# A change to a kernel

A Trainium2 kernel in Tile. Each change is traced through the code before it is run; then its result is given, and at the end why.

## The inputs

From the reference program:

~~~python
D_MODEL = 2048
BATCH = 1
SEQ = 256
DEPTH = 1
P_DIM = 256
EPS = 1e-6
NEG = -1e30
BRANCH_WIDTH = 2048
N_BRANCH = 3
A_INNER = BRANCH_WIDTH
A_HEAD_DIM = 64
A_HEADS = A_INNER // A_HEAD_DIM
A_GROUPS = 8
A_STATE = 128
A_CONV = 4
A_CONV_CH = A_INNER + 2 * A_GROUPS * A_STATE
A_CHUNK = 128
B_HEADS = 16
B_KV_HEADS = 4
B_HEAD_DIM = BRANCH_WIDTH // B_HEADS
B_KV_DIM = B_KV_HEADS * B_HEAD_DIM
CMP_LEN = 32
CMP_STRIDE = 16
CMP_HIDDEN = 256
SEL_LEN = 64
SEL_TOPK = 16
SEL_LOCAL = 2
WINDOW = 512
Q_BLOCK = 128
C_HEADS = 8
C_HEAD_DIM = BRANCH_WIDTH // C_HEADS
C_CHUNK = 128
ROPE_BASE = 10000.0
IN_SIZES = (
    A_INNER, A_INNER, A_GROUPS * A_STATE, A_GROUPS * A_STATE, A_HEADS,
    BRANCH_WIDTH, B_KV_DIM, B_KV_DIM, B_KV_DIM, B_KV_DIM, B_KV_DIM, B_KV_DIM, 3 * B_HEADS, BRANCH_WIDTH,
    BRANCH_WIDTH, BRANCH_WIDTH, BRANCH_WIDTH, BRANCH_WIDTH,
    N_BRANCH * D_MODEL,
)
IN_DIM = sum(IN_SIZES)
kernel_name = 'hybrid_ssd_nsa_retention_block'
~~~

The reference program's inputs, by name, type and shape:

~~~text
x: float32 [1, 256, 2048]
p: float32 [1, 1, 256, 256]
norm_pre: float32 [1, 2048]
norm_post: float32 [1, 2048]
w_in: float32 [1, 2048, 27728]
conv_w: float32 [1, 4, 4096]
conv_b: float32 [1, 4096]
dt_bias: float32 [1, 32]
a_log: float32 [1, 32]
d_skip: float32 [1, 32]
ssm_norm: float32 [1, 2048]
cmp_pe: float32 [1, 2, 32, 128]
cmp_w1: float32 [1, 2, 4096, 256]
cmp_w2: float32 [1, 2, 256, 128]
ret_norm: float32 [1, 2048]
w_branch: float32 [1, 3, 2048, 2048]
w_out: float32 [1, 2048, 2048]
ple_proj: float32 [1, 256, 2048]
ple_gate: float32 [1, 2048, 2048]
ple_norm: float32 [1, 2048]
~~~

## The kernel

This version passes the check below. Parts that the changes do not touch are left out, as marked.

~~~python
from contextlib import ExitStack
import numpy as np
import concourse.bass as bass
import concourse.tile as tile
from concourse import mybir
F32 = mybir.dt.float32
F32R = mybir.dt.float32r
AF = mybir.ActivationFunctionType
ALU = mybir.AluOpType
AX = mybir.AxisListType
P = 128
D = 2048
KT = D // P
T = 256
EPS = 1e-6
NEG = -1e30
CH = 512
OFF = dict(xa=0, za=2048, ba=4096, ca=5120, dta=6144, q=6176, kc=8224, vc=8736, ks=9248, vs=9760,
           kw=10272, vw=10784, gb=11296, zb=11344, qc=13392, kcc=15440, vcc=17488, zc=19536, gm=21584)
def plan():
    s = []
    def add(kind, n):
        s.extend(((kind, n), j) for j in range(4))
    def mix(a, b):
        for j in range(4):
            s.append((a, j))
            s.append((b, j))
    for kind, cnt in (("ba", 2), ("ca", 2), ("xa", 4), ("za", 4)):
        for n in range(cnt):
            add(kind, n)
            if kind == "ba" and n == 0:
                s.append((("sm", 0), 0))
    add("gmA", 0)
    for n in range(4):
        if n < 3:
            add("gmA", n + 1)
        add("wA", n)
    add("kc", 0)
    add("vc", 0)
    mix(("ks", 0), ("cmp", 0))
    mix(("vs", 0), ("cmp", 1))
    add("kw", 0)
    add("vw", 0)
    for n in range(4):
        add("q", n)
        add("zb", n)
    add("gmB", 0)
    add("qc", 0)
    for n in range(4):
        if n < 3:
            add("gmB", n + 1)
        add("wB", n)
    for n in range(4):
        if n:
            add("qc", n)
        add("kcc", n)
        add("vcc", n)
    for n in range(4):
        add("zc", n)
    for n in range(4):
        add("gmC", n)
    for n in range(4):
        add("wC", n)
    for n in range(4):
        add("wo", n)
    s.append((("pp", 0), 0))
    s.append((("pp", 0), 1))
    for n in range(4):
        add("pg", n)
    return s
class K:
    pass
def build(ctx, tc, I, out, LA=3, SA=2, HB=4, WARM=9):
    nc = tc.nc
    ST = plan()
    NP = len(ST)
    SM = ST.index((("sm", 0), 0))
    const = ctx.enter_context(tc.tile_pool(name="const", bufs=1))
    big = ctx.enter_context(tc.tile_pool(name="big", bufs=1))
    stream = ctx.enter_context(tc.tile_pool(name="stream", bufs=1))
    work = ctx.enter_context(tc.tile_pool(name="work", bufs=1))
    psum = ctx.enter_context(tc.tile_pool(name="psum", bufs=1, space=bass.MemoryType.PSUM))
    _n = [0]
    def nm(x):
        _n[0] += 1
        return f"{x}_{_n[0]}"
    def W(tag, shape, bufs=2, dt=F32):
        return work.tile(shape, dt, name=nm(tag), tag=tag, bufs=bufs)
    def BIG(tag, shape, dt=F32):
        return big.tile(shape, dt, name=nm(tag), tag=tag, bufs=1)
    def PS(tag, shape, bufs):
        return psum.tile(shape, F32, name=nm(tag), tag=tag, bufs=bufs)
    def mmbank():
        return PS("mm", [P, CH], 4)
    def tpbank(shape):
        return PS("tp", shape, 2)
    def bgbank(shape):
        return PS("bg", shape, 2)
    nodep = mybir.DependencyInfo(mybir.DependencyClass.NoSync, mybir.DependencyReason.DATA)
    class Chain:
        def __init__(self):
            self.last = None
        def mm(self, o, lhsT, rhs, start, stop):
            i = nc.tensor.matmul(o, lhsT, rhs, start=start, stop=stop)
            ins = getattr(i, "ins", i)
            if self.last is not None:
                tc.add_manual_dep(ins, self.last, nodep, reason="accumulation groups of a bank in order")
            self.last = ins.name
    def mm1(o, lhsT, rhs):
        nc.tensor.matmul(o, lhsT, rhs, start=True, stop=True)
    cst = const.tile([P, I["cst"].shape[1]], F32, name="cst")
    vec = const.tile([P, I["vec"].shape[1]], F32, name="vec")
    npre = const.tile([P, KT], F32, name="npre")
    nc.scalar.dma_start(npre, I["npre"])
    CP = K()
    o = 0
    for n, shp in CST:
        w = int(np.prod(shp))
        ap = cst[:, o:o + w]
        if len(shp) == 2:
            ap = ap.rearrange("p (a b) -> p a b", a=shp[0])
        setattr(CP, n, ap)
        o += w
    V = K()
    o = 0
    for n, shp in VEC:
        w = int(np.prod(shp))
        ap = vec[:, o:o + w]
        if len(shp) == 2:
            ap = ap.rearrange("p (a b) -> p a b", a=shp[0])
        elif len(shp) == 3:
            ap = ap.rearrange("p (a b c) -> p a b c", a=shp[0], b=shp[1])
        setattr(V, n, ap)
        o += w
    ident = CP.ident
    mhalf = const.tile([P, 1], F32, name="mhalf")
    nc.vector.memset(mhalf, -0.5)
    ones = const.tile([P, 1], F32, name="ones")
    nc.vector.memset(ones, 1.0)
    ld = const.tile([P, 1], F32, name="ld")
    nc.scalar.activation(ld, ones, AF.Copy)
    def rsqrt(dst, src, n):
        w = src.shape[-1]
        t = W("rs", [P, w], 2)
        nc.vector.tensor_scalar(t, src, 1.0 / n, EPS, ALU.mult, ALU.add)
        nc.gpsimd.tensor_tensor(out=dst, in0=t, in1=mhalf.to_broadcast([P, w]), op=ALU.pow)
    def tr(dst, src, k=P):
        nc.tensor.transpose(dst, src, ident[0:k, 0:k])
    raw = {}
    spl = {}
    def load(s):
        if ST[s][0][0] == "sm":
            raw[s] = stream.tile([P, KT, 80], F32, name=nm("raw"), tag="raw", bufs=3)
            nc.sync.dma_start(raw[s], I["ws"])
            return
        raw[s] = stream.tile([P, 4 * CH], F32, name=nm("raw"), tag="raw", bufs=3)
        if s < 4:
            return
        nc.sync.dma_start(raw[s], I["wst"][s if s < SM else s - 1])
    def split(s):
        if ST[s][0][0] == "sm":
            hi, lo = BIG("mg", [P, 2, KT, 80], F32R), None
            hi, lo = hi[:, 0], hi[:, 1]
            nc.scalar.activation(hi, raw[s], AF.Copy)
            nc.vector.tensor_sub(lo, raw[s], hi.bitcast(F32))
            spl[s] = (hi, lo)
            del raw[s]
            return
        hs, ls = [], []
        for h in range(2):
            hi = stream.tile([P, 2 * CH], F32R, name=nm("hi"), tag="hi", bufs=HB)
            lo = stream.tile([P, 2 * CH], F32R, name=nm("lo"), tag="lo", bufs=HB)
            hs.append(hi)
            ls.append(lo)
            if s >= 4:
                r = raw[s][:, h * 2 * CH:(h + 1) * 2 * CH]
                nc.scalar.activation(hi, r, AF.Copy)
                nc.vector.tensor_sub(lo, r, hi.bitcast(F32))
        spl[s] = (hs, ls)
        if s >= 4:
            del raw[s]
    xh = BIG("xh", [P, KT, T], F32R)
    xl = BIG("xl", [P, KT, T], F32R)
    xtr = BIG("yh", [P, KT, T])
    xsq = BIG("yl", [P, KT, T])
    ssq = BIG("y", [P, 2, T])
    wz = W("u1", [P, CH], 2, mybir.dt.bfloat16)
    nc.vector.memset(wz, 0.0)
    wps = bgbank([P, CH])
    for i in range(WARM):
        nc.tensor.matmul(wps, wz[:, 0:P], wz, start=True, stop=True)
    def first(q):
        load(q)
        step = 1 if q == 0 else 2
        for k in range(0, 4, step):
            kk = slice(4 * q + k, 4 * q + k + step)
            nc.sync.dma_start(xtr[:, kk, :], I["xT"][:, kk, :])
            nc.sync.dma_start(raw[q][:, k * CH:(k + step) * CH], I["wst"][q][:, k * CH:(k + step) * CH])
    def first_split(q):
        split(q)
        hs, ls = spl[q]
        for k in range(4):
            kk = 4 * q + k
            nc.scalar.activation(xh[:, kk, :], xtr[:, kk, :], AF.Copy, scale=npre[:, kk:kk + 1])
            nc.vector.scalar_tensor_tensor(xl[:, kk, :], xtr[:, kk, :], npre[:, kk:kk + 1], xh[:, kk, :].bitcast(F32),
                                           ALU.mult, ALU.subtract)
            r = raw[q][:, k * CH:(k + 1) * CH]
            hi = hs[k // 2][:, (k % 2) * CH:(k % 2 + 1) * CH]
            nc.scalar.activation(hi, r, AF.Copy)
            nc.vector.tensor_sub(ls[k // 2][:, (k % 2) * CH:(k % 2 + 1) * CH], r, hi.bitcast(F32))
        del raw[q]
    rstd = const.tile([P, 2], F32, name="rstd")
    rsc = const.tile([P, 2], F32, name="rsc")
    qsc = const.tile([P, 2, 8], F32, name="qsc")
    ksc = const.tile([P, 2, 8], F32, name="ksc")
    selr = const.tile([P, 32], F32R, name="selr")
    def stats():
        for k in range(0, KT, 2):
            nc.scalar.activation(xsq[:, k:k + 2, :], xtr[:, k:k + 2, :], AF.Square)
            if k == 0:
                continue
            nc.gpsimd.tensor_tensor(out=ssq, in0=xsq[:, 0:2, :] if k == 2 else ssq, in1=xsq[:, k:k + 2, :], op=ALU.add)
        ps = bgbank([P, 2])
        ch = Chain()
        for t in range(2):
            for i in range(2):
                ch.mm(ps[:, t:t + 1], ssq[:, i, t * P:(t + 1) * P], ones, i == 0, i == 1)
        rsqrt(rstd, ps, D)
        nc.vector.tensor_scalar_mul(rsc, rstd, 128.0 ** -0.5)
        for t in range(2):
            nc.vector.tensor_scalar_mul(qsc[:, t, :], CP.xi[:, t, :], rk[t])
            nc.vector.tensor_scalar_mul(ksc[:, t, :], CP.gneg[:, t, :], rk[t])
        nc.scalar.activation(selr, CP.sel, AF.Copy)
    rk = [rstd[:, t:t + 1] for t in range(2)]
    sg = const.tile([P, 2, 48], F32, name="sg")
    dt = const.tile([P, 2, 32], F32, name="dt")
    a = const.tile([P, 2, 2, 32], F32, name="a")
    acs = const.tile([P, 2, 32], F32, name="acs")
    acsT = const.tile([P, 2, P], F32R, name="acsT")
    nc.vector.memset(acsT.bitcast(F32), 0.0)
    dend = const.tile([P, 32], F32, name="dend")
    eacs = const.tile([P, 32], F32, name="eacs")
    def small(wsh, wsl):
        ps = mmbank()
        for k in range(KT):
            for i, (x_, w_) in enumerate(((xh, wsh), (xh, wsl), (xl, wsh))):
                nc.tensor.matmul(ps[0:80, 0:T], w_[:, k, :], x_[:, k, :], start=(k == 0 and i == 0),
                                 stop=(k == KT - 1 and i == 2))
        sT = W("u1", [80, T], 2)
        nc.scalar.activation(sT, ps[0:80, 0:T], AF.Copy)
        pst = tpbank([P, 2, 80])
        for t in range(2):
            tr(pst[:, t, :], sT[:, t * P:(t + 1) * P], 80)
        pss = [pst[:, t, :] for t in range(2)]
        v = W("dtv", [P, 2, 32], 1)
        for t in range(2):
            nc.vector.scalar_tensor_tensor(v[:, t, :], pss[t][:, 0:32], rk[t], V.dtb, ALU.mult, ALU.add)
            nc.scalar.activation(sg[:, t, :], pss[t][:, 32:80], AF.Sigmoid, scale=rk[t])
# ... lines 259 to 276 left out
        for t in range(2):
            for i in range(2):
                nc.vector.scalar_tensor_tensor(a[:, t, i, :], ea, -1.0, dt[:, t, :], ALU.mult, ALU.mult)
        ps = bgbank([P, 3, 32])
        mm1(ps[:, 0, :], CP.tri, a[:, 0, 0, :])
        mm1(ps[:, 1, :], CP.tri, a[:, 1, 0, :])
# ... lines 283 to 285 left out
        nc.scalar.activation(eacs, ps[:, 1, :], AF.Exp)
        psT = bgbank([64, 2, P])
        for c in range(2):
            mm1(psT[:, c, :], a[:, c].rearrange("p i h -> p (i h)"), CP.tri)
        nc.scalar.activation(acsT[0:64], psT, AF.Copy)
        nc.vector.tensor_tensor(out=acsT[32:64], in0=psT[32:64], in1=acsT[32:64].bitcast(F32), op=ALU.subtract)
    S = K()
    S.ev = {}
    def evac_raw(ps, scale):
        r = W("ev", [P, CH], 4)
        nc.scalar.activation(r, ps, AF.Copy, scale=scale)
        return r
    def to_T(rows, pair):
        tp = tpbank([P, 2, T])
        for jj in range(2):
            for t in range(2):
                c0 = (2 * pair + jj) * P
                tr(tp[:, jj, t * P:(t + 1) * P], rows[t][:, c0:c0 + P])
        return tp
# ... lines 305 to 317 left out
    def bg_ba(n):
        if n == 0:
            S.BC = BIG("yl", [P, 16, T])
            S.misc = BIG("mg", [P, 2, D])
            S.y = BIG("y", [P, 2, D])
        conv([S.ev["ba", n, t] for t in range(2)], 16 + 4 * n, lambda pr: S.BC[:, 4 * n + 2 * pr:4 * n + 2 * pr + 2, :])
        tp = tpbank([P, 4, P])
        for g in range(4):
            tr(tp[:, g, :], S.BC[:, 4 * n + g, 0:P])
        S.Bn = S.misc[:, 1, 0:1024].rearrange("p (g n) -> p g n", g=8)
        nc.scalar.activation(S.Bn[:, 4 * n:4 * n + 4, :], tp, AF.Copy)
    def bg_ca(n):
        conv([S.ev["ca", n, t] for t in range(2)], 24 + 4 * n,
             lambda pr: S.BC[:, 8 + 4 * n + 2 * pr:8 + 4 * n + 2 * pr + 2, :])
        S.CB = S.misc[:, 0, :].rearrange("p (c g l) -> p c g l", c=2, g=8)
        for c in range(2):
            csl = slice(c * P, (c + 1) * P)
            ps = bgbank([P, 4, P])
            for g in range(4):
                mm1(ps[:, g, :], S.BC[:, 4 * n + g, csl], S.BC[:, 8 + 4 * n + g, csl])
            nc.vector.tensor_tensor(out=S.CB[:, c, 4 * n:4 * n + 4, :], in0=ps,
                                    in1=CP.tri.unsqueeze(1).to_broadcast([P, 4, P]), op=ALU.mult)
    def bg_xa(n):
        xs = [W("u2", [P, 2, T], 2) for _ in range(2)]
        conv([S.ev["xa", n, t] for t in range(2)], 4 * n, lambda pr: xs[pr])
        hsl = slice(8 * n, 8 * n + 8)
        ysl = slice(n * CH, (n + 1) * CH)
        def bc(v):
            return v.unsqueeze(2).to_broadcast([P, 8, 64])
        xdt = []
        for c in range(2):
# ... lines 349 to 354 left out
            nc.vector.tensor_tensor(out=S.y[:, c, ysl].rearrange("p (h d) -> p h d", h=8), in0=tph,
                                    in1=bc(V.dsk[:, hsl]), op=ALU.mult)
            xdt.append(xd)
        xe = W("u3", [P, 8, 64], 4)
        nc.gpsimd.tensor_tensor(out=xe, in0=xdt[0], in1=bc(dend[:, hsl]), op=ALU.mult)
        st = bgbank([P, CH])
        for gi in range(2):
            mm1(st[:, gi * 256:(gi + 1) * 256], S.Bn[:, 2 * n + gi, :],
                xe.rearrange("p h d -> p (h d)")[:, gi * 256:(gi + 1) * 256])
        sts = W("u3", [P, CH], 4)
        nc.scalar.activation(sts, st, AF.Copy)
        yd = [bgbank([P, CH]) for _ in range(2)]
        for gi in range(2):
            g = 2 * n + gi
            M = [W("u5", [P, 4, P], 2) for _ in range(2)]
# ... lines 370 to 385 left out
        for c in range(2):
            nc.vector.tensor_tensor(out=S.y[:, c, ysl], in0=yd[c], in1=S.y[:, c, ysl], op=ALU.add)
        yo = bgbank([P, CH])
        for gi in range(2):
            mm1(yo[:, gi * 256:(gi + 1) * 256], S.BC[:, 8 + 2 * n + gi, P:2 * P], sts[:, gi * 256:(gi + 1) * 256])
        tmp = W("u6", [P, 8, 64], 2)
        nc.vector.tensor_tensor(out=tmp, in0=yo.rearrange("p (h d) -> p h d", h=8), in1=bc(eacs[:, hsl]), op=ALU.mult)
        nc.gpsimd.tensor_tensor(out=S.y[:, 1, ysl], in0=S.y[:, 1, ysl], in1=tmp.rearrange("p h d -> p (h d)"),
                                op=ALU.add)
    def ev_z(ps, n, t):
        sz = W("ev", [P, CH], 4)
        nc.scalar.activation(sz, ps, AF.Silu, scale=rk[t])
        ysl = S.y[:, t, n * CH:(n + 1) * CH]
        nc.vector.tensor_tensor(out=ysl, in0=ysl, in1=sz, op=ALU.mult)
    def put_T(tp, hi, lo, ct, gain):
        if gain is None:
            nc.scalar.activation(hi[:, ct:ct + 2, :], tp, AF.Copy)
            nc.vector.tensor_tensor(out=lo[:, ct:ct + 2, :], in0=tp, in1=hi[:, ct:ct + 2, :].bitcast(F32),
                                    op=ALU.subtract)
        else:
            for jj in range(2):
                c = ct + jj
                nc.scalar.activation(hi[:, c, :], tp[:, jj, :], AF.Copy, scale=gain[:, c:c + 1])
                nc.vector.scalar_tensor_tensor(lo[:, c, :], tp[:, jj, :], gain[:, c:c + 1], hi[:, c, :].bitcast(F32),
                                               ALU.mult, ALU.subtract)
    def bg_z(n, gain):
        if n == 0:
            S.yh = BIG("yh", [P, KT, T], F32R)
            S.yl = BIG("yl", [P, KT, T], F32R)
        for pr in range(2):
            tp = to_T([S.y[:, t, n * CH:(n + 1) * CH] for t in range(2)], pr)
            put_T(tp, S.yh, S.yl, 4 * n + 2 * pr, gain)
    def bg_zb(n):
        for pr in range(2):
            tp = to_T([S.ev["zb", n, t] for t in range(2)], pr)
            sl = slice(4 * n + 2 * pr, 4 * n + 2 * pr + 2)
            nc.vector.tensor_tensor(out=S.y[:, sl, :], in0=S.y[:, sl, :], in1=tp, op=ALU.mult)
        if n < 3:
            return
        S.yh = BIG("yh", [P, KT, T], F32R)
        S.yl = BIG("yl", [P, KT, T], F32R)
        for c in range(0, KT, 2):
            nc.scalar.activation(S.yh[:, c:c + 2, :], S.y[:, c:c + 2, :], AF.Copy)
            nc.vector.tensor_tensor(out=S.yl[:, c:c + 2, :], in0=S.y[:, c:c + 2, :],
                                    in1=S.yh[:, c:c + 2, :].bitcast(F32), op=ALU.subtract)
    def bg_za(n):
        if n == 0:
            S.ssA = W("ssA", [P, 2, 4], 1)
        for t in range(2):
            jk = W("u6", [P, CH], 2)
            nc.scalar.activation(jk, S.y[:, t, n * CH:(n + 1) * CH], AF.Square, accum_out=S.ssA[:, t, n:n + 1])
        bg_z(n, V.ssm)
        if n == 3:
            s2 = W("s2", [P, 2], 1)
            nc.vector.tensor_reduce(s2, S.ssA, AX.X, ALU.add)
            S.rA = const.tile([P, 2], F32, name="rA")
            rsqrt(S.rA, s2, D)
    def bg_k(kind):
        rows = [S.ev[kind, 0, t] for t in range(2)]
        if kind == "ks":
            S.k2 = BIG("yh", [P, 2, 4, 2, 272], F32R)
        for pr in range(2):
            tp = to_T(rows, pr)
            if kind in ("kc", "vc"):
                if pr == 0:
                    S.kcT = W("gate", [P, 4, T], 1)
                nc.scalar.activation(S.kcT[:, 2 * pr:2 * pr + 2, :], tp, AF.Copy)
            else:
                sl = slice(2 * pr, 2 * pr + 2)
                c0 = 0 if kind == "ks" else P
                hi, lo = (S.k2[:, i, sl, :, c0:c0 + P] for i in range(2))
                tpv = tp.rearrange("p g (c n) -> p g c n", c=2)
# ... lines 458 to 481 left out
    def bg_cmpout(i, ps):
        cs = W("u4", [P, 256], 2)
        nc.scalar.activation(cs[0:120, :], ps[0:120, 0:256], AF.Copy)
        hp = bgbank([P, 2, P])
        for kt in range(2):
            mm1(hp[:, kt, :], cs[0:120, kt * P:(kt + 1) * P], S.sid[0:120, :])
        hid = W("u5", [P, 2, P], 2)
        nc.scalar.activation(hid, hp, AF.Silu)
        op = bgbank([P, 4, P])
        ch = Chain()
        if i == 0:
            for kt in range(2):
                ch.mm(op[:, 0, :], S.w2[:, 0, kt, :], hid[:, kt, :], kt == 0, kt == 1)
            src = op[:, 0, :].rearrange("p (g n) -> p g n", g=4)[:, :, 0:16]
            hi, lo = (S.k2[:, i, :, 0, 256:272] for i in range(2))
            nc.scalar.activation(hi, src, AF.Copy)
            nc.vector.tensor_tensor(out=lo, in0=src, in1=hi.bitcast(F32), op=ALU.subtract)
            return
        h8 = []
        for kt in range(2):
            src = hid[:, kt, :].rearrange("p (g n) -> p g n", g=4)[:, :, 0:16]
            h8.append(W("u4", [P, 4, 8, 16], 2))
            nc.vector.tensor_copy(h8[kt], src.unsqueeze(2).to_broadcast([P, 4, 8, 16]))
        for g in range(4):
            for kt in range(2):
                ch.mm(op[:, g, :], h8[kt][:, g].rearrange("p r n -> p (r n)"), S.w2[:, 1, kt, :], kt == 0, kt == 1)
        S.vc2 = W("vc2", [P, 2, 4, P], 1, F32R)
        nc.scalar.activation(S.vc2[:, 0], op, AF.Copy)
        nc.vector.tensor_tensor(out=S.vc2[:, 1], in0=op, in1=S.vc2[:, 0].bitcast(F32), op=ALU.subtract)
        S.bd = [W("bd", [P, 4, P], 2, F32R) for _ in range(2)]
        for bd in S.bd:
            nc.gpsimd.memset(bd.bitcast(F32), 0.0)
# ... lines 514 to 589 left out
        def mix(t, prs, pcT):
            tsl = slice(t * P, (t + 1) * P)
            ob = bgbank([P, 4, P])
            och = Chain()
            for b in range(2):
                for kt in range(t + 1):
                    tp = tpbank([P, 4, P])
                    for r in range(4):
                        tr(tp[:, r, :], prs[r][:, b, kt * P:(kt + 1) * P])
                    ph = W("u1", [P, 4, P], 2, F32R)
                    pl = W("u2", [P, 4, P], 2, F32R)
                    nc.scalar.activation(ph, tp, AF.Copy)
                    nc.vector.tensor_tensor(out=pl, in0=tp, in1=ph.bitcast(F32), op=ALU.subtract)
                    for i, (a_, b_) in enumerate(((0, ph), (0, pl), (1, ph))):
                        och.mm(ob, S.v2[:, a_, b, kt, g * P:(g + 1) * P], b_, b == 0 and kt == 0 and i == 0, False)
            for i in range(2):
                och.mm(ob, S.vc2[:, i, g, :], pcT, False, i == 1)
            nc.scalar.activation(S.y[:, 4 * g:4 * g + 4, tsl], ob, AF.Copy)
# ... lines 608 to 611 left out
    def ev_rot(ps, kind, n, t):
# ... lines 613 to 617 left out
        for h in range(2):
            sc_ = tab[:, t, 2 * n + h:2 * n + h + 1]
            for dst, cs in ((t1, CP.cos), (t2, CP.sin)):
                nc.vector.scalar_tensor_tensor(dst[:, h], psv[:, h], sc_,
                                               cs[:, t, :].unsqueeze(1).to_broadcast([P, 2, P]), ALU.mult, ALU.mult)
        nc.gpsimd.tensor_tensor(out=rot[:, :, 0, :], in0=t1[:, :, 0, :], in1=t2[:, :, 1, :], op=ALU.subtract)
        nc.gpsimd.tensor_tensor(out=rot[:, :, 1, :], in0=t2[:, :, 0, :], in1=t1[:, :, 1, :], op=ALU.add)
        return rot
    def bg_vcc(n):
        if n == 0:
            S.y = BIG("y", [P, 2, D])
        for h in range(2):
            hd = 2 * n + h
            tt = []
            for kind in ("qc", "kcc"):
                rows = [S.ev[kind, n, t].rearrange("p h e d -> p (h e d)") for t in range(2)]
                tp = to_T(rows, h)
                x_ = W("u4" if kind == "qc" else "u5", [P, 2, T], 2)
                nc.scalar.activation(x_, tp, AF.Copy)
                tt.append(x_)
            qT, kT = tt
            sp = bgbank([P, 3, P])
            ch = Chain()
            for c in range(2):
                for d in range(2):
                    ch.mm(sp[:, 0:2, :] if c == 0 else sp[:, 2, :], kT[:, d, c * P:(c + 1) * P], qT[:, d, c * P:], d == 0,
                          d == 1)
            Sm = W("u6", [P, 3, P], 2)
# ... lines 646 to 650 left out
            nc.vector.tensor_tensor(out=S2[:, 1], in0=Sm, in1=S2[:, 0].bitcast(F32), op=ALU.subtract)
            v = [[x_[:, h * 256:(h + 1) * 256] for x_ in S.ev["vcc", n, t]] for t in range(2)]
            ob = bgbank([P, 2, 256])
            ch = Chain()
            for c, j, t in ((0, 0, 0), (1, 1, 0), (1, 2, 1)):
                for i, (a_, b_) in enumerate(((0, 0), (0, 1), (1, 0))):
                    ch.mm(ob[:, c, :], S2[:, a_, j, :], v[t][b_], i == 0 and t == 0, i == 2 and t == c)
            st6 = W("st6", [P, 2, 6], 2)
            mv = W("mv", [P, 2, 2], 2)
            rs = W("rs2", [P, 2], 2)
            for c in range(2):
                nc.vector.bn_stats(st6[:, c, :], ob[:, c, :])
                nc.vector.bn_aggr(mv[:, c, :], st6[:, c, :])
            rsqrt(rs, mv[:, :, 1], 1)
            for c in range(2):
                nc.vector.tensor_scalar(S.y[:, c, hd * 256:(hd + 1) * 256], ob[:, c, :], mv[:, c, 0:1], rs[:, c:c + 1],
                                        ALU.subtract, ALU.mult)
    def ev_w(ps, br, n, t):
        sl = slice(n * CH, (n + 1) * CH)
        g = S.gate[n][t]
        if br == "A":
            if n == 0 and t == 0:
                S.mg = BIG("mg", [P, 2, D])
            nc.vector.scalar_tensor_tensor(S.mg[:, t, sl], ps, S.rA[:, t:t + 1], g, ALU.mult, ALU.mult)
        else:
            tmp = W("u6", [P, CH], 2)
            nc.vector.tensor_tensor(out=tmp, in0=ps, in1=g, op=ALU.mult)
            nc.gpsimd.tensor_tensor(out=S.mg[:, t, sl], in0=S.mg[:, t, sl], in1=tmp, op=ALU.add)
    def ev_gm(ps, br, n, t):
        if t == 0:
            if n == 0:
                S.gate = {}
            if br == "C":
                if n == 0:
                    S.gC = BIG("y", [P, 2, D])
                S.gate[n] = [S.gC[:, i, n * CH:(n + 1) * CH] for i in range(2)]
            else:
                g = W("gate", [P, 2, CH], 1) if n % 2 else None
                S.gate[n] = [g[:, i, :] if g is not None else W("ev", [P, CH], 4) for i in range(2)]
        nc.scalar.activation(S.gate[n][t], ps, AF.Sigmoid, scale=rk[t])
    def bg_wC(n):
        if n == 0:
            S.mh = BIG("xh", [P, KT, T], F32R)
            S.ml = BIG("xl", [P, KT, T], F32R)
        for pr in range(2):
            tp = to_T([S.mg[:, t, n * CH:(n + 1) * CH] for t in range(2)], pr)
            put_T(tp, S.mh, S.ml, 4 * n + 2 * pr, None)
    def ev_wo(ps, n, t):
        if n == 0 and t == 0:
            S.x1 = BIG("mg", [P, 2, D])
            S.xr = BIG("y", [P, 2, D])
            for tt in range(2):
                nc.sync.dma_start(S.xr[:, tt, :], I["xn"][tt])
            S.gn = []
            for m in range(4):
                S.gn.append(W("u3", [P, CH], 4))
                nc.sync.dma_start(S.gn[m], I["npost"][:, m * CH:(m + 1) * CH])
            S.pT = W("u1", [P, 2, T], 2)
            nc.sync.dma_start(S.pT, I["pT"])
            S.ph = W("u4", [P, 2, T], 2, F32R)
            S.pl = W("u4", [P, 2, T], 2, F32R)
# ... lines 712 to 721 left out
        jk = W("u6", [P, CH], 2)
        nc.scalar.activation(jk, ps, AF.Square, accum_out=S.ss1[:, t, n:n + 1])
        nc.vector.tensor_tensor(out=S.x1[:, t, sl], in0=ps, in1=S.gn[n], op=ALU.mult)
        if n == 3:
            if t == 0:
                S.x1h = BIG("yh", [P, KT, T], F32R)
                S.x1l = BIG("yl", [P, KT, T], F32R)
            fin_x1(t)
    def tot(ss, t, dst):
        s = W("tot", [P, 1], 2)
        nc.vector.tensor_reduce(s, ss[:, t, :], AX.X, ALU.add)
        rsqrt(dst[:, t:t + 1], s, D)
    def fin_x1(t):
        tot(S.ss1, t, S.r1)
# ... lines 736 to 746 left out
        for n in range(4):
            sl = slice(n * CH, (n + 1) * CH)
            jk = W("u6", [P, CH], 2)
            nc.scalar.activation(jk, S.x1[:, t, sl], AF.Square, accum_out=S.ss2[:, t, n:n + 1])
        tot(S.ss2, t, S.r2)
    def mm_pp(j, hs, ls):
        if j == 0:
            S.e = BIG("xh", [P, 2, D])
            S.ge = S.e
        S.pn = BIG("xl", [P, D])
        nc.sync.dma_start(S.pn, I["plen"])
        for nn in range(2):
            n = 2 * j + nn
            for t in range(2):
                ps = mmbank()
                tsl = slice(t * P, (t + 1) * P)
                for k in range(2):
                    wh = hs[nn][:, k * CH:(k + 1) * CH]
                    wl = ls[nn][:, k * CH:(k + 1) * CH]
                    for i, (x_, w_) in enumerate(((S.ph, wh), (S.ph, wl), (S.pl, wh))):
                        nc.tensor.matmul(ps, x_[:, k, tsl], w_, start=(k == 0 and i == 0), stop=(k == 1 and i == 2))
                nc.scalar.activation(S.e[:, t, n * CH:(n + 1) * CH], ps, AF.Copy)
    def ev_pg(ps, n, t, half=None):
        c0, w = (n * CH, CH) if half is None else (n * CH + half * 256, 256)
        sl = slice(c0, c0 + w)
        g = W("ev", [P, w], 4)
        nc.scalar.activation(g, ps, AF.Sigmoid, scale=S.r2[:, t:t + 1])
        nc.vector.tensor_tensor(out=g, in0=g, in1=S.e[:, t, sl], op=ALU.mult)
        jk = W("u6", [P, w], 2)
        col = n if half is None else n + half
        nc.scalar.activation(jk, g, AF.Square, accum_out=S.ss3[:, t, col:col + 1])
        nc.vector.tensor_tensor(out=S.ge[:, t, sl], in0=g, in1=S.pn[:, sl], op=ALU.mult)
        if n < 3 or half == 0:
            return
        tot(S.ss3, t, S.r3)
        ot = out[t * P:(t + 1) * P]
        for c0, c1 in ((1408, 1728), (1728, 2048)):
            nc.scalar.activation(S.ge[:, t, c0:c1], S.ge[:, t, c0:c1], AF.Copy, scale=S.r3[:, t:t + 1])
            nc.gpsimd.tensor_tensor(out=S.ge[:, t, c0:c1], in0=S.ge[:, t, c0:c1], in1=S.x1[:, t, c0:c1], op=ALU.add)
        for c0, c1 in ((0, 704), (704, 1408)):
            nc.vector.scalar_tensor_tensor(S.ge[:, t, c0:c1], S.ge[:, t, c0:c1], S.r3[:, t:t + 1], S.x1[:, t, c0:c1],
                                           ALU.mult, ALU.add)
            nc.sync.dma_start(ot[:, c0:c1], S.ge[:, t, c0:c1])
        nc.scalar.dma_start(ot[:, 1408:2048], S.ge[:, t, 1408:2048])
    def evac(ch, ps, t):
        kind, n = ch
        if kind in ("ba", "ca", "xa", "kc", "vc", "ks", "kw"):
            S.ev[kind, n, t] = evac_raw(ps, rk[t])
        elif kind == "vcc":
            hi, lo = (W("ev", [P, CH], 4, F32R) for _ in range(2))
            nc.scalar.activation(hi, ps, AF.Copy, scale=rk[t])
            nc.vector.scalar_tensor_tensor(lo, ps, rk[t], hi.bitcast(F32), ALU.mult, ALU.subtract)
            S.ev[kind, n, t] = hi, lo
        elif kind == "q":
            S.ev[kind, n, t] = evac_raw(ps, rsc[:, t:t + 1])
        elif kind in ("vs", "vw"):
            if kind == "vs" and t == 0:
                S.v2 = BIG("yl", [P, 2, 2, 2, CH], F32R)
            b = 0 if kind == "vs" else 1
            hi = S.v2[:, 0, b, t, :]
            nc.scalar.activation(hi, ps, AF.Copy, scale=rk[t])
            nc.vector.scalar_tensor_tensor(S.v2[:, 1, b, t, :], ps, rk[t], hi.bitcast(F32), ALU.mult, ALU.subtract)
        elif kind in ("qc", "kcc"):
            S.ev[kind, n, t] = ev_rot(ps, kind, n, t)
        elif kind == "zb":
            S.ev[kind, n, t] = W("ev", [P, CH], 4)
            nc.scalar.activation(S.ev[kind, n, t], ps, AF.Silu, scale=rk[t])
        elif kind in ("za", "zc"):
            ev_z(ps, n, t)
        elif kind[:2] == "gm":
            ev_gm(ps, kind[2], n, t)
        elif kind in ("wA", "wB", "wC"):
            ev_w(ps, kind[1], n, t)
        elif kind == "wo":
            ev_wo(ps, n, t)
        elif kind == "pg":
            ev_pg(ps, n, t)
    def after(ch):
        kind, n = ch
        f = {"ba": lambda: bg_ba(n), "ca": lambda: bg_ca(n), "xa": lambda: bg_xa(n), "za": lambda: bg_za(n),
             "kc": lambda: bg_cmpin(0), "vc": lambda: bg_cmpin(1), "ks": lambda: bg_k("ks"), "kw": lambda: bg_k("kw"),
             "q": lambda: bg_q(n), "zb": lambda: bg_zb(n), "vcc": lambda: bg_vcc(n),
             "zc": lambda: bg_z(n, V.ret), "wC": lambda: bg_wC(n)}.get(kind)
        if f:
            f()
    def lhs(kind):
        if kind in ("wA", "wB", "wC"):
            return S.yh, S.yl
        if kind == "wo":
            return S.mh, S.ml
        if kind == "pg":
            return S.x1h, S.x1l
        return xh, xl
    acc = {}
    def mm_part(ch, j, t, hs, ls, half=None):
        H, L = lhs(ch[0])
        key = (ch, t, half)
        if j == 0:
            acc[key] = mmbank() if half is None else bgbank([P, 256])
        ps = acc[key]
        tsl = slice(t * P, (t + 1) * P)
        c0, c1 = (0, CH) if half is None else (half * 256, half * 256 + 256)
        for k in range(4):
            wh, wl = (w[k // 2][:, (k % 2) * CH + c0:(k % 2) * CH + c1] for w in (hs, ls))
            kk = 4 * j + k
            nc.tensor.matmul(ps, H[:, kk, tsl], wh, start=(kk == 0), stop=False)
            nc.tensor.matmul(ps, H[:, kk, tsl], wl, start=False, stop=False)
            nc.tensor.matmul(ps, L[:, kk, tsl], wh, start=False, stop=(kk == KT - 1))
        if j == 3:
            if half is None:
                evac(ch, ps, t)
            else:
                ev_pg(ps, ch[1], t, half)
            del acc[key]
    cacc = {}
    def mm_cmp(i, j, hs, ls):
        if j == 0:
            cacc[i] = bgbank([P, CH])
        ps = cacc[i]
        for l8 in range(8):
            l = 8 * j + l8
            for q, w_ in enumerate((hs, ls)):
                nc.tensor.matmul(ps[0:120, 0:256], S.blk[i][:, l, :], w_[l8 // 4][:, (l8 % 4) * 256:(l8 % 4 + 1) * 256],
                                 start=(l == 0 and q == 0), stop=(l == 31 and q == 1))
        if j == 3:
            bg_cmpout(i, ps)
    for q in range(4):
        first(q)
    nc.sync.dma_start(cst, I["cst"])
    nc.sync.dma_start(vec, I["vec"])
    done = [4, 4]
    pend = []
    def ahead(s):
        while done[0] <= min(s + LA, NP - 1):
            load(done[0])
            done[0] += 1
            while done[1] <= min(s + SA, done[0] - 1):
                split(done[1])
                done[1] += 1
        while done[1] <= min(s + SA, NP - 1):
            split(done[1])
            done[1] += 1
    def flush():
        while pend:
            after(pend.pop(0))
    s = 0
    while s < NP:
        ch, j = ST[s]
        two = (ch == ("wo", 3) and j == 2) or (ch == ("pg", 0) and j == 0) or (ch == ("pg", 3) and j == 2)
        if s < 4:
            first_split(s)
            if s == 1:
                stats()
        ahead(s)
        if ch[0] == "cmp":
            flush()
            mm_cmp(ch[1], j, *spl[s])
        elif ch[0] == "sm":
            flush()
            small(*spl[s])
        elif ch[0] == "pp":
            mm_pp(j, *spl[s])
        elif two:
            ahead(s + 1)
            with tc.manual_schedule(engines={nc.tensor.engine}) if ch == ("pg", 3) else ExitStack():
                for t, half in ((0, None), (1, 0), (1, 1)) if ch == ("pg", 3) else ((0, None), (1, None)):
                    mm_part(ch, j, t, *spl[s], half)
                    flush()
                    mm_part(ch, j + 1, t, *spl[s + 1], half)
            del spl[s]
            s += 1
            j += 1
        else:
            for t, half in ((0, None), (1, 0), (1, 1)) if ch == ("pg", 3) else ((0, None), (1, None)):
                mm_part(ch, j, t, *spl[s], half)
                flush()
        del spl[s]
        if j == 3:
            pend.append(ch)
        s += 1
CST = [("ident", (P,)), ("tri", (P,)), ("stri", (P,)), ("cos", (2, P)), ("sin", (2, P)),
       ("causal", (P,)), ("cadd", (2, 16)), ("cmul", (2, 16)), ("xi", (2, 8)), ("gneg", (2, 8)), ("sel", (32,))]
VEC = [("ssm", (16,)), ("ret", (16,)), ("cw", (32, 4)), ("cb", (32,)), ("dtb", (32,)), ("alog", (32,)),
       ("dsk", (32,)), ("pe", (2, 32))]
_lg = np.log1p(-np.exp2(-5.0 - np.arange(8)))
def constants():
    i = np.arange(P)
    c = {}
    c["ident"] = np.eye(P)
    c["tri"] = i[:, None] <= i[None, :]
    c["stri"] = i[:, None] > i[None, :]
    inv = np.float32(10000.0) ** (-np.arange(0, 256, 2, dtype=np.float32) / np.float32(256))
    pos = np.arange(T, dtype=np.float32)
    ang = (pos[:, None] * inv[None, :]).astype(np.float32)
    c["cos"] = np.cos(ang).reshape(2, P, P).transpose(1, 0, 2)
    c["sin"] = np.sin(ang).reshape(2, P, P).transpose(1, 0, 2)
    tt = np.arange(T).reshape(2, P).T
    c["causal"] = np.where(i[None, :] <= i[:, None], 0.0, NEG)
    n = np.arange(16)
    ok = (n * 16 + 31)[None, None, :] <= tt[:, :, None]
    c["cadd"] = np.where(ok, 0.0, NEG)
    c["cmul"] = ok
    c["xi"] = np.exp(_lg * (tt[:, :, None] + 1.0))
    c["sel"] = (i[:, None] % 32 == np.arange(32)[None, :]) & (i[:, None] < 64)
    c["gneg"] = np.exp(-_lg * (tt[:, :, None] + 1.0)) / 16.0
    return np.ascontiguousarray(
        np.concatenate([np.asarray(c[k], np.float64).reshape(P, -1) for k, _ in CST], 1).astype(np.float32))
def stacked_identity():
    sid = np.zeros((P, P))
    for g in range(4):
        for n in range(15):
            sid[g * 15 + n, g * 32 + n] = sid[60 + g * 15 + n, g * 32 + n] = 1
    return sid.astype(np.float32)
def layout(inputs):
    f = {k: np.asarray(v) for k, v in inputs.items()}
    w_in = f["w_in"][0]
    def cols(x):
        return x.reshape(-1, P).T
    def rep(x):
        return np.broadcast_to(x[None, :], (P, x.shape[0]))
    def block(w):
        return w.reshape(4, 4, P, CH).transpose(0, 2, 1, 3).reshape(4, P, 4 * CH)
    def chunk(kind, n):
        sl = slice(n * CH, (n + 1) * CH)
        if kind[:2] == "gm":
            o = OFF["gm"] + D * "ABC".index(kind[2]) + n * CH
            return w_in[:, o:o + CH]
        if kind in ("wA", "wB", "wC"):
            return f["w_branch"][0, "ABC".index(kind[1])][:, sl]
        if kind == "wo":
            return f["w_out"][0][:, sl]
        if kind == "pg":
            return f["ple_gate"][0][:, sl]
        o = OFF[kind] + n * CH
        w = w_in[:, o:o + CH]
        if kind in ("qc", "kcc"):
            w = w.reshape(D, 2, P, 2).transpose(0, 1, 3, 2).reshape(D, CH)
        return w
    ST = plan()
    ST.remove((("sm", 0), 0))
    wst = np.empty((len(ST), P, 4 * CH), np.float32)
    cache = {}
    for s, (ch, j) in enumerate(ST):
        if ch[0] == "cmp":
            w = f["cmp_w1"][0, ch[1]].reshape(4, 8, P, 256)[j]
            wst[s] = w.transpose(1, 0, 2).reshape(P, 2048)
        elif ch[0] == "pp":
            w = f["ple_proj"][0][:, j * 1024:(j + 1) * 1024].reshape(2, P, 2, CH)
            wst[s] = w.transpose(1, 2, 0, 3).reshape(P, 2048)
        else:
            if ch not in cache:
                cache[ch] = block(chunk(*ch))
            wst[s] = cache[ch][j]
    ws = np.concatenate([w_in[:, OFF["dta"]:OFF["dta"] + 32], w_in[:, OFF["gb"]:OFF["gb"] + 48]], 1)
    v = {"ssm": cols(f["ssm_norm"][0]), "ret": cols(f["ret_norm"][0]),
         "cw": f["conv_w"][0].reshape(4, 32, P).transpose(2, 1, 0), "cb": cols(f["conv_b"][0]),
         "dtb": rep(f["dt_bias"][0]), "alog": rep(f["a_log"][0]), "dsk": rep(f["d_skip"][0]),
         "pe": f["cmp_pe"][0].transpose(2, 0, 1)}
    x = f["x"][0]
    return {
        "wst": wst,
        "ws": np.ascontiguousarray(ws.reshape(KT, P, 80).transpose(1, 0, 2)),
        "xT": np.ascontiguousarray(x.T.reshape(KT, P, T).transpose(1, 0, 2)),
        "xn": np.ascontiguousarray(x.reshape(2, P, D)),
        "pT": np.ascontiguousarray(f["p"][0, 0].T.reshape(2, P, T).transpose(1, 0, 2)),
        "npost": np.ascontiguousarray(rep(f["norm_post"][0])),
        "plen": np.ascontiguousarray(rep(f["ple_norm"][0])),
        "w2": np.ascontiguousarray(f["cmp_w2"][0].reshape(2, 2, P, P).transpose(2, 0, 1, 3)),
        "sid": stacked_identity(),
        "npre": np.ascontiguousarray(cols(f["norm_pre"][0])),
        "vec": np.ascontiguousarray(np.concatenate([v[k].reshape(P, -1) for k, _ in VEC], 1)),
        "cst": constants(),
    }
def kernel(**inputs):
    import concourse.bacc as bacc
    from concourse.bass_utils import run_bass_kernel_spmd
    arrays = layout(inputs)
    nc = bacc.Bacc("TRN2", target_bir_lowering=False, num_devices=1, dynamic_dma_scratch_size=2048)
    I = {n: nc.dram_tensor(n, a.shape, mybir.dt.from_np(a.dtype), kind="ExternalInput").ap() for n, a in arrays.items()}
    out = nc.dram_tensor("out_0_dram", (T, D), F32, kind="ExternalOutput").ap()
    with tile.TileContext(nc, schedule_with_timeline_sim=True) as tc:
        with ExitStack() as ctx:
            build(ctx, tc, I, out)
    r = run_bass_kernel_spmd(nc, [arrays], core_ids=[0])
    return r.results[0]["out_0_dram"].reshape(1, T, D)
~~~

## The check

Each version is built for the chip and then run in the instruction-level simulator with its race detector on. The run must end, and the outputs must be finite and agree with the reference within bounds. A version can fail by a data race, a semaphore race, a deadlock, NaN or inf, wrong values, a read of memory that it has not written, or a refusal by the build. The simulator fills memory that was never written with NaN and refuses most reads of bytes that still belong to an earlier tile. Tile gives a tile its slot at its first write; tiles of one tag take their slots in the order in which the code first writes them, while other ready work may be reordered; a deadlock over slots is found when the kernel is built.

## Change 1, to the kernel above

~~~diff
--- before.py
+++ after.py
@@ -20,7 +20,10 @@
 def plan():
     s = []
     def add(kind, n):
-        s.extend(((kind, n), j) for j in range(4))
+        for j in range(4):
+            s.append(((kind, n), j))
+            if (kind, n) == ("ba", 1) and j in (1, 2):
+                s.append((("xn", j - 1), 0))
     def mix(a, b):
         for j in range(4):
             s.append((a, j))
@@ -28,7 +31,7 @@
     for kind, cnt in (("ba", 2), ("ca", 2), ("xa", 4), ("za", 4)):
         for n in range(cnt):
             add(kind, n)
-            if kind == "ba" and n == 0:
+            if kind == "ba" and n == 1:
                 s.append((("sm", 0), 0))
     add("gmA", 0)
     for n in range(4):
@@ -74,7 +77,7 @@
     nc = tc.nc
     ST = plan()
     NP = len(ST)
-    SM = ST.index((("sm", 0), 0))
+    WI = [sum(c[0] not in ("sm", "xn") for c, _ in ST[:i]) for i in range(NP)]
     const = ctx.enter_context(tc.tile_pool(name="const", bufs=1))
     big = ctx.enter_context(tc.tile_pool(name="big", bufs=1))
     stream = ctx.enter_context(tc.tile_pool(name="stream", bufs=1))
@@ -148,6 +151,7 @@
         nc.tensor.transpose(dst, src, ident[0:k, 0:k])
     raw = {}
     spl = {}
+    dma = [None]
     def load(s):
         if ST[s][0][0] == "sm":
             raw[s] = stream.tile([P, KT, 80], F32, name=nm("raw"), tag="raw", bufs=3)
@@ -156,8 +160,19 @@
         raw[s] = stream.tile([P, 4 * CH], F32, name=nm("raw"), tag="raw", bufs=3)
         if s < 4:
             return
-        nc.sync.dma_start(raw[s], I["wst"][s if s < SM else s - 1])
+        dma[0] = nc.sync.dma_start(raw[s], I["xn"][ST[s][0][1]] if ST[s][0][0] == "xn" else I["wst"][WI[s]])
     def split(s):
+        if ST[s][0][0] == "xn":
+            t = ST[s][0][1]
+            nc.scalar.activation(xj, raw[s], AF.Square, accum_out=ssx[:, t:t + 1])
+            spl[s] = None
+            del raw[s]
+            if t == 1:
+                stats()
+                for ev in late:
+                    evac(*ev)
+                pend.append(("ba", 0))
+            return
         if ST[s][0][0] == "sm":
             hi, lo = BIG("mg", [P, 2, KT, 80], F32R), None
             hi, lo = hi[:, 0], hi[:, 1]
@@ -182,8 +197,8 @@
     xh = BIG("xh", [P, KT, T], F32R)
     xl = BIG("xl", [P, KT, T], F32R)
     xtr = BIG("yh", [P, KT, T])
-    xsq = BIG("yl", [P, KT, T])
-    ssq = BIG("y", [P, 2, T])
+    xj = BIG("yl", [P, D])
+    ssx = const.tile([P, 2], F32, name="ssx")
     wz = W("u1", [P, CH], 2, mybir.dt.bfloat16)
     nc.vector.memset(wz, 0.0)
     wps = bgbank([P, CH])
@@ -215,17 +230,7 @@
     ksc = const.tile([P, 2, 8], F32, name="ksc")
     selr = const.tile([P, 32], F32R, name="selr")
     def stats():
-        for k in range(0, KT, 2):
-            nc.scalar.activation(xsq[:, k:k + 2, :], xtr[:, k:k + 2, :], AF.Square)
-            if k == 0:
-                continue
-            nc.gpsimd.tensor_tensor(out=ssq, in0=xsq[:, 0:2, :] if k == 2 else ssq, in1=xsq[:, k:k + 2, :], op=ALU.add)
-        ps = bgbank([P, 2])
-        ch = Chain()
-        for t in range(2):
-            for i in range(2):
-                ch.mm(ps[:, t:t + 1], ssq[:, i, t * P:(t + 1) * P], ones, i == 0, i == 1)
-        rsqrt(rstd, ps, D)
+        rsqrt(rstd, ssx, D)
         nc.vector.tensor_scalar_mul(rsc, rstd, 128.0 ** -0.5)
         for t in range(2):
             nc.vector.tensor_scalar_mul(qsc[:, t, :], CP.xi[:, t, :], rk[t])
@@ -838,6 +843,7 @@
             return S.x1h, S.x1l
         return xh, xl
     acc = {}
+    late = []
     def mm_part(ch, j, t, hs, ls, half=None):
         H, L = lhs(ch[0])
         key = (ch, t, half)
@@ -853,7 +859,9 @@
             nc.tensor.matmul(ps, H[:, kk, tsl], wl, start=False, stop=False)
             nc.tensor.matmul(ps, L[:, kk, tsl], wh, start=False, stop=(kk == KT - 1))
         if j == 3:
-            if half is None:
+            if ch == ("ba", 0):
+                late.append((ch, ps, t))
+            elif half is None:
                 evac(ch, ps, t)
             else:
                 ev_pg(ps, ch[1], t, half)
@@ -872,13 +880,15 @@
             bg_cmpout(i, ps)
     for q in range(4):
         first(q)
-    nc.sync.dma_start(cst, I["cst"])
-    nc.sync.dma_start(vec, I["vec"])
     done = [4, 4]
     pend = []
     def ahead(s):
         while done[0] <= min(s + LA, NP - 1):
             load(done[0])
+            if done[0] == 5:
+                with tc.issue_after(getattr(dma[0], "ins", dma[0])):
+                    nc.sync.dma_start(cst, I["cst"])
+                    nc.sync.dma_start(vec, I["vec"])
             done[0] += 1
             while done[1] <= min(s + SA, done[0] - 1):
                 split(done[1])
@@ -895,10 +905,10 @@
         two = (ch == ("wo", 3) and j == 2) or (ch == ("pg", 0) and j == 0) or (ch == ("pg", 3) and j == 2)
         if s < 4:
             first_split(s)
-            if s == 1:
-                stats()
         ahead(s)
-        if ch[0] == "cmp":
+        if ch[0] == "xn":
+            pass
+        elif ch[0] == "cmp":
             flush()
             mm_cmp(ch[1], j, *spl[s])
         elif ch[0] == "sm":
@@ -921,7 +931,7 @@
                 mm_part(ch, j, t, *spl[s], half)
                 flush()
         del spl[s]
-        if j == 3:
+        if j == 3 and ch != ("ba", 0):
             pend.append(ch)
         s += 1
 CST = [("ident", (P,)), ("tri", (P,)), ("stri", (P,)), ("cos", (2, P)), ("sin", (2, P)),
@@ -983,7 +993,7 @@
             w = w.reshape(D, 2, P, 2).transpose(0, 1, 3, 2).reshape(D, CH)
         return w
     ST = plan()
-    ST.remove((("sm", 0), 0))
+    ST = [c for c in ST if c[0][0] not in ("sm", "xn")]
     wst = np.empty((len(ST), P, 4 * CH), np.float32)
     cache = {}
     for s, (ch, j) in enumerate(ST):
~~~

### Trace

1. The diff, in order.
   - `plan`: inserts `(("xn",0),0)` and `(("xn",1),0)` after j=1 and j=2 of `("ba",1)`; the `sm` step moves from after `ba 0` to after `ba 1`.
   - `WI` replaces `SM` as the index into `I["wst"]`.
   - `dma = [None]`: holds the last weight or `xn` load that `load` issues, `sm` apart; `load` reads `I["xn"]` for `xn` steps into tag `raw` (3 slots).
   - `split`: an `xn` branch squares `raw[s]` into `xj` with `accum_out=ssx[:, t:t+1]`; at t=1 it runs `stats()`, the `late` evacuations and appends `("ba",0)` to `pend`.
   - `xsq` (tag `yl`) becomes `xj` [P, D]; `ssq` (tag `y`) becomes const `ssx` [P, 2].
   - `stats`: the square/add/matmul block and its `bg` bank go; `rsqrt` reads `ssx`.
   - `late`: ba 0's two `mm` banks are kept unevacuated.
   - `cst`/`vec` DMAs move into `ahead`, under `tc.issue_after`.
   - Main loop: no `stats()` at s=1, `xn` steps do no matmul, `ba 0` is not appended at j=3.
   - `layout` drops `xn` from the weight list.

2. Step numbers in the new plan: ba0 j0..3 are s=0..3; ba1 j0 is 4, j1 is 5, xn0 is 6, ba1 j2 is 7, xn1 is 8, ba1 j3 is 9, sm is 10, ca0 j0 is 11. `WI[4]`=4, `WI[5]`=5, `WI[7]`=6, `WI[9]`=7, `WI[11]`=8. `layout` removes the same entries in the same order, so ba1 j2 is array row 6 and ca0 j0 is row 8. The weight index agrees.

3. `ahead` by hand, LA=3 and SA=2, `done=[4,4]`.
   - s=0: 4 <= 3 is false, nothing.
   - s=1: load 4.
   - s=2: load 5, `done[0] == 5` holds, cst and vec are issued; split 4.
   - s=3: load 6 (xn0), split 5.
   - s=4: load 7, split 6 (ssx column 0).
   - s=5: load 8 (xn1), split 7.
   - s=6: load 9, split 8 (ssx column 1, then `stats`, late, pend).
   - s=7: load 10 (sm), split 9.
   - s=8: load 11, split 10 (sm).
   At load 5 `dma[0]` is set, so `issue_after` receives a real instruction on the same queue engine as the two DMAs.

4. Are the `xn` operands legal? `I["xn"][t]` is [128, 2048] float32, and `raw[s]` is [P, 4*CH] = [128, 2048]. `xj` is [128, 2048], 8 KiB per partition in a tag whose largest tiles take 16 KiB, so `yl` does not grow. `ssx[:, 0:1]` and `ssx[:, 1:2]` are both written at s=4 and s=6 before `rsqrt(rstd, ssx, D)` reads them. Row statistics over D with tokens on partitions give the same sum that the ones-matmul gave. This closes on shapes and on program order.

5. Does anything read `rk` before `stats`? The first candidate is the evacuation of ba 0 at s=3. It now goes to `late.append((ch, ps, t))`, with both entries in the list before split 8 at s=6. `evac` then reads `rk[t]` after `stats`. ba1's evacuation is at s=9. The removed ones-matmul fed only `rsqrt`, so no other reader loses its producer. Closed by the order of `stats()` and the `for ev in late` loop.

6. Do the four `mm` slots suffice? ba0 t0 and t1 hold two from s=0 to the late evacuations at s=6; ba1 t0 and t1 take the other two at s=4. The next `mmbank()` is in `small` at s=10, after ba0's banks have been evacuated by instructions that need only `xn`, `cst` and ACT/DVE work. The evacuations need `ssx`, which needs `raw` slots: xn1 takes a slot released by the split of an earlier tile, which depends at most on `hi`/`lo` slots freed by earlier matmuls. No wait on ba1's completion appears. Closed.

7. Tags `yl` and `y`: `xj` is last accessed in split 8; `S.BC` is created at bg_ba(0), later. `S.y` follows no earlier tile in `y` now that `ssq` is gone. Closed by the order of split 8 before the flush.

8. Now tag `mg`, one slot (`BIG` uses `bufs=1`). Two tiles meet there early: `BIG("mg", [P, 2, KT, 80], F32R)` in `split` of `sm`, and `S.misc = BIG("mg", [P, 2, D])` in `bg_ba(0)`. In the version before the change, sm was step 4 and was split at s=2, while `bg_ba(0)` ran in the flush at s=4. The sm tile was written first, and `S.misc` waited for `small`'s matmuls, which need nothing from `S.misc`.
   Which is first now?

9. Split 8 at s=6 appends `("ba",0)`. Step 6 is `xn` and takes `pass`, with no flush. At s=7 `ahead(7)` splits step 9 only, because min(7+2) = 9. Then `mm_part(ba1, 2, t=0)` and `flush()` run `bg_ba(0)`: `S.misc` is created and first written by `nc.scalar.activation(S.Bn[:, 4 * n:4 * n + 4, :], tp, AF.Copy)`, with `S.Bn` a view of `S.misc[:, 1, 0:1024]`. The sm split comes at s=8 in `ahead(8)`, with first write `nc.scalar.activation(hi, raw[s], AF.Copy)`. In code order `S.misc` is therefore the first tile of `mg`, and sm the second.

10. When is `S.misc` released? Only after all its accessors, among them these: `bg_ba(1)` writes `S.Bn`, `bg_ca` writes `S.CB`, and `bg_xa` reads `S.Bn` in `mm1(st[:, ...], S.Bn[:, 2 * n + gi, :], xe...)`, for n=0..3. That matmul also reads `xe`, made by `in0=xdt[0], in1=bc(dend[:, hsl])`. So the last accesses of `S.misc` need `dend`.

11. Who writes `dend`? It is a const tile with no printed write; lines of `small` (283 to 285) are left out, so its write itself is not visible. The same cycle can be closed on printed lines alone. `dt` and `a` come from `small`, and `eacs` is written there by `nc.scalar.activation(eacs, ps[:, 1, :], AF.Exp)`. `bg_xa(0)` reads `eacs` in `in1=bc(eacs[:, hsl])` on `yo`, into `tmp`, tag `u6` with two slots. `yo` is one of two `bg` slots, released only after that read. `bg_xa(1)` and later need `bg` slots for `st` and `yd`, and their matmuls read `S.Bn`. So `bg_xa(1)`'s read of `S.misc` waits for `bg_xa(0)`'s read of `eacs`, hence for `small`.

12. The cycle: the first write of the sm weights waits for the `mg` slot; the slot waits for `bg_xa(1..3)`; those wait for `eacs` through the `bg` slots; `eacs` waits for `small`'s matmuls on `wsh` and `wsl`; those wait for the sm weights. Could the scheduler write the sm tile first? Tiles of one tag are first written in code order, so no reordering breaks the cycle. `small` also has its own `bg` tiles ahead of `bg_xa`'s, which only adds to the waiting.

13. Remaining places. Moving `cst` and `vec` later still puts them before `stats` (s=6) and `conv` (s=7), with tracked reads. `del spl[6]` and `del spl[8]` find `None` entries. `xn` has j=0, so nothing is appended to `pend` for it. None of these fails.

14. Weighing: the index, the statistics and the held banks all close. The one-slot tag `mg` does not: delaying sm past the flush that runs `bg_ba(0)` reverses the two tiles and makes a circular wait on every schedule. It should appear while the kernel is built, before any value is computed. The forecast is a slot deadlock.

Verdict before the run: it deadlocks (chance of passing: 3 in 100).

### Result

The version deadlocked.

~~~text
DeadlockException: Deadlock detected!
Tile mg_66_490 (needed by I-491, InstActivation from kernel.py::179) is waiting for a slot of tag 'mg' of pool 'big' (bufs=1); all of that tag's slots are held by mg_58_438.
Tile raw_102_711 (needed by I-712, InstDMACopy from kernel.py::163) is waiting for a slot of tag 'raw' of pool 'stream' (bufs=3); all of that tag's slots are held by raw_52_415, raw_74_531, raw_95_675.
Tile hi_96_677 (needed by I-679, InstActivation from kernel.py::192) is waiting for a slot of tag 'hi' of pool 'stream' (bufs=4); all of that tag's slots are held by hi_68_495, hi_70_499, hi_75_533, hi_77_537.
If the tiles on a line above must be live at the same time, raise bufs= for their tag or give some of them another tag.
  line 1037, in kernel: with tile.TileContext(nc, schedule_with_timeline_sim=True) as tc:
~~~

## Trying a fix

Steps 9 to 12 found it: mg_58_438 is S.misc, and mg_66_490 is the sm weight tile; the raw and hi lines follow from that wait. The repair needs a slot for sm outside the cycle; tag y, freed by ssq's removal, has one until bg_xa(0).

~~~diff
--- before.py
+++ after.py
@@ -175,5 +175,5 @@
             return
         if ST[s][0][0] == "sm":
-            hi, lo = BIG("mg", [P, 2, KT, 80], F32R), None
+            hi, lo = BIG("y", [P, 2, KT, 80], F32R), None
             hi, lo = hi[:, 0], hi[:, 1]
             nc.scalar.activation(hi, raw[s], AF.Copy)
~~~

The sm weights become the first tile of y. S.y is created earlier but first written in bg_xa(0), after small in code order, and small's matmuls need nothing from S.y. S.misc becomes the first tile of mg. The sm tile takes 10 KiB per partition against S.y's 16 KiB, so the tag does not grow. Left-out lines, or a fault that the deadlock hid in the new statistics, remain the risk; a pass is likely. Chance of passing: 88 in 100.

The patched version passed the check.

The run confirms that moving the sm weights out of `mg` ends the deadlock and that no other fault fails the check; the patched version was not run on a chip. The patch cures the fault and keeps the whole change. The first write of `S.y` now waits for the matmuls of `small`. A slot outside `mg` was not strictly needed: with `("ba", 0)` appended to `pend` in the sm branch of `split` instead, the sm tile would be written ahead of `S.misc` in `mg`. That repair is untested.

## Why change 1 failed

The deciding rule is one slot per tag, granted in order of first writes: a tile may not stand ahead of another in its tag if its own release needs a result computed from that other tile. `BIG` gives `mg` one slot with `bufs=1`. Before change 1, sm was split at s=2, ahead of `bg_ba(0)` at s=4, and that order protected these lines.

On a chip. The build stops while the instructions are being ordered, so no program exists and nothing reaches a chip.

The trace in hindsight. Steps 8 and 9 decided the order in `mg`, and the last sentence of step 12 gives a way back through `small`. Step 11 is false in "So `bg_xa(1)`'s read of `S.misc` waits for `bg_xa(0)`'s read of `eacs`", taken of the read of `S.Bn` that it argues from. With two `bg` slots, `yo` holds one and the next `st` can use the other; the `yo` of `bg_xa(1)` also waits for `eacs`, so by that route the reads of `S.Bn` in `bg_xa(2)` are the first held (only the `st` matmuls are printed reading `S.Bn`). The firmer link is the one step 12 adds at its end: the `bg` tiles of `small` precede those of `bg_ca` and `bg_xa`. Step 11 is also false in "closed on printed lines alone": `eacs` and those `bg` tiles are computed from `a`, which reads `dt`, and no write of `dt` is printed. That part of the circle is inferred from left-out lines of `small`. Step 11 left the write of `dend`, on left-out lines, unused. Step 6 is false in "need only `xn`, `cst` and ACT/DVE work": `rsqrt` does its `ALU.pow` on `nc.gpsimd`, though the conclusion on the `mm` slots stands.

To carry over. When a step is moved later in a software-pipelined plan, list for each one-slot tag its tiles in first-write order, and check that no tile now ahead needs, before its last use, a result computed from a tile behind it.
